# A change to a kernel

A Trainium2 kernel in Tile. Each change is traced through the code before it is run; then its result is given, and at the end why.

## The inputs

From the reference program:

~~~python
D_MODEL = 1024
BATCH = 1
SEQ = 256
DEPTH = 1
CTX_LEN = 256
GRID_W = 64
POOL_WINDOWS = (2, 4, 8, 16)
POOL_GROUPS = len(POOL_WINDOWS)
POOL_GROUP_DIM = 128
POOL_WIDTH = POOL_GROUPS * POOL_GROUP_DIM
GLA_HEADS = 4
GLA_DK = D_MODEL // 2
GLA_DV = D_MODEL
GLA_HK = GLA_DK // GLA_HEADS
GLA_HV = GLA_DV // GLA_HEADS
GLA_GATE_RANK = 16
GLA_GATE_NORMALIZER = 16.0
GLA_CHUNK = 64
N_BRANCHES = 2
IN_WIDTHS = (POOL_WIDTH, GLA_DK, GLA_DK, GLA_DV, GLA_DV, N_BRANCHES * D_MODEL, 2 * GLA_GATE_RANK)
IN_SPLITS = tuple(int(s) for s in np.cumsum(IN_WIDTHS)[:-1])
D_IN = int(sum(IN_WIDTHS))
N_GROUPS = 4
EXPERTS_PER_GROUP = 8
N_EXPERTS = N_GROUPS * EXPERTS_PER_GROUP
TOP_K_IN_GROUP = 2
D_EXPERT = D_MODEL // 2
MOD_CHUNKS = 6
EPS = 1e-6
DEPTH_2 = 2
CHUNK = 64
RMS_EPS = 1e-6
DN_WIDTH = D_MODEL // 2
DN_DHEAD = 128
DN_HEADS = DN_WIDTH // DN_DHEAD
DN_CONV = 4
SA_WIDTH = D_MODEL // 4
SA_DHEAD = 64
SA_HEADS = SA_WIDTH // SA_DHEAD
SA_DKV = SA_DHEAD
IDX_HEADS = 4
def setup_inputs(seed=0):
    out = dict(first_inputs(seed))
    for name, value in second_inputs(seed + 1).items():
        if name != "x":
            out[name + "_2"] = value
    return out
def setup_inputs(seed=0):
    import zlib
    import numpy as np
    out = dict(_drawn_inputs(seed))
    spreads = {}
    factors = {'router_grp_b': 8.0,
     'router_exp_b': 4.342,
     'hg_lb_2': 8.0,
     'hg_norm_2': 10.397,
     'gla_onorm_g': 2.914,
     'dn_norm_2': 5.892,
     'g_ffn_post_2': 3.044}
    for name, (base, spread) in spreads.items():
        noise = np.random.default_rng([zlib.crc32(name.encode()), seed]).standard_normal(out[name].shape)
        drawn = base * np.exp(spread * noise) if base else spread * noise
        out[name] = jnp.asarray(drawn.astype(out[name].dtype))
    for name, factor in factors.items():
        out[name] = (out[name] * factor).astype(out[name].dtype)
    return out
~~~

## The kernel

This version passes the check below. Parts that the changes do not touch are left out, as marked.

~~~python
import contextlib
import itertools
import numpy as _np
import concourse.bass as bass
import concourse.tile as tile
from concourse import mybir
F32 = mybir.dt.float32
F32R = mybir.dt.float32r
BF16 = mybir.dt.bfloat16
I32 = mybir.dt.int32
AF = mybir.ActivationFunctionType
OP = mybir.AluOpType
AX = mybir.AxisListType
P = 128
S = 256
D = 1024
KJ = D // P
EPS = 1e-6
BIG = 3.0e38
N_EXP = 32
CAP = 64
D_FF = 2816
def _consts():
# ... lines 24 to 47 left out
    return names, _np.concatenate([_np.asarray(c[n], _np.float32) for n in names], axis=1)
# ... lines 49 to 53 left out
class K:
    stages = ("b1", "moe", "b2")
    def __init__(self, tc, ins, out, dbg=None):
        self.tc, self.nc, self.i, self.out, self.dbg = tc, tc.nc, ins, out, dbg or {}
# ... lines 58 to 60 left out
    def c(self, name):
        k = _CI[name]
        t, k = ((self.cst, k) if k < N_CONST1 else (self.cstb, k - N_CONST1) if k < N_CONST2
                else (self.cst2, k - N_CONST2))
        return t[:, k * P:(k + 1) * P]
    def wtile(self):
        return self.wst.tile([P, 2048], F32, name="w", tag="w")
# ... lines 68 to 79 left out
    def bk(self, user="dense"):
        return self.bank(next(self.rings[user]))
# ... lines 82 to 85 left out
    def level(self, k, order=None):
        tc = self.tc
        kept = tc.cur_priority
        tc.cur_priority = self.levels.get(k, self.base + 40000 * (order or self.now).index(k))
# ... lines 90 to 92 left out
    def rsq(self, v, scale=1.0, tag=""):
        V, pool = self.nc.vector, self.sml
        n = v.shape[-1]
        k2 = -_np.sign(scale) * (abs(scale) / 2) ** (1 / 3)
# ... lines 97 to 99 left out
        V.tensor_scalar(t.bitcast(I32), v.bitcast(I32), 1, None, op0=OP.logical_shift_right)
        magic = 0x5F3759DF + int(_np.log2(abs(k1)) * 2 ** 23) - 2 ** 31
        V.tensor_scalar(y.bitcast(I32), t.bitcast(I32), -1, magic, op0=OP.mult, op1=OP.add)
        def vy2():
            if n == 1:
                V.tensor_scalar(t, y, y, v, op0=OP.mult, op1=OP.mult)
            else:
                V.tensor_tensor(t, y, y, op=OP.mult)
                V.tensor_tensor(t, t, v, op=OP.mult)
        vy2()
        V.scalar_tensor_tensor(t, t, float(-10 / 3 * k1 ** 2), t, op0=OP.add, op1=OP.mult)
        V.scalar_tensor_tensor(y, t, float(5 * k1 ** 4), y, op0=OP.add, op1=OP.mult)
        vy2()
# ... lines 113 to 119 stand in the diff
        v = self.sml.tile([P, 1], F32, name="pv", tag=f"pv{tag}", bufs=2)
        for n in range(2):
            self.square(x[:, n * 512:(n + 1) * 512], ss[:, n:n + 1])
        self.nc.vector.tensor_scalar(v, ss[:, 0:1], ss[:, 1:2], D * EPS, op0=OP.add, op1=OP.add)
        return v
    normed0, first = None, []
    def diag(self, r, first=None):
        dg = self.sml.tile([P, P], F32, name="dg", tag="dg", bufs=2)
        ins = self.nc.vector.tensor_scalar(dg, self.c("ident"), r, None, op0=OP.mult).ins
        if first in self.hold:
            self.normed0 = ins
        return dg
    hold = (1,)
    def split(self, hi, lo, src):
        self.nc.scalar.copy(hi, src)
        with self.tc.issue_after(self.normed0) if self.normed0 else contextlib.nullcontext():
            self.nc.vector.tensor_sub(lo, src, hi.bitcast(F32))
    def hl(self, shape):
        hi = self.spl.tile([P, 1024], F32R, name="whi", tag="whi")
        lo = self.spl.tile([P, 1024], F32R, name="wlo", tag="wlo")
        n = shape[0] * shape[1]
        return [t[:, :n].rearrange("p (j c) -> p j c", j=shape[0]) for t in (hi, lo)]
    def mm(self, out, l, r, start=True, stop=True):
        return self.nc.tensor.matmul(out, l, r, start=start, stop=stop, skip_group_check=True)
# ... lines 144 to 147 left out
    def dense(self, view, pieces, X, evac, tokens=False, blocks=((0, P), (P, P)), apart=False, slot="w"):
        width = sum(n for _, n in pieces)
        kj = view.shape[1]
        w = self.slot(self.first.pop() if self.first else slot)[:, :kj * width].rearrange("p (j c) -> p j c", j=kj)
# ... lines 152 to 155 left out
        if not isinstance(X, list):
            X = [X]
        accs = [self.bk() for _ in X]
        def mms(a, xh, xl, hi, lo, j0):
            for n in range(2):
                for j in range(4):
                    k = j0 + j
                    first, last = k == 0 and n == 0, k == kj - 1
                    if tokens:
                        ts = slice(n * P, (n + 1) * P)
                        self.mm3(a[:, n * S:n * S + width], xh[:, k, ts], xl[:, k, ts], hi[:, j, :], lo[:, j, :],
                                 first, last)
                    else:
                        s0, m = blocks[n]
                        self.mm3(a[:m, n * S:(n + 1) * S], hi[:, j, s0:s0 + m], lo[:, j, s0:s0 + m],
                                 xh[:, k, :], xl[:, k, :], first, last)
        parts = []
        for j0 in range(0, kj, 4):
            hi, lo = self.hl((4, width))
            self.split(hi, lo, w[:, j0:j0 + 4, :])
            if apart:
                parts.append((hi, lo, j0))
            else:
                for a, (xh, xl) in zip(accs, X):
                    mms(a, xh, xl, hi, lo, j0)
        if apart:
            for a, (xh, xl) in zip(accs, X):
                for p in parts:
                    mms(a, xh, xl, *p)
        evac(*(a.rearrange("p (n t) -> p n t", n=2)[:, :, :width if tokens else S] for a in accs))
    def build(self):
        tc, nc = self.tc, self.nc
        with (tc.tile_pool(name="const", bufs=1) as self.cp,
              tc.tile_pool(name="spl", bufs=2) as self.spl,
              tc.tile_pool(name="sml", bufs=1) as self.sml,
              tc.tile_pool(name="wst", bufs=2) as self.wst,
              tc.tile_pool(name="ps", bufs=1, space=bass.MemoryType.PSUM) as self.psA):
# ... lines 193 to 222 left out
        return self.p8.tile([P, 2048], dt, name=name, tag=tag, bufs=self.n8[tag])
    def block1(self):
        tc = self.tc
        with (tc.tile_pool(name="p8", bufs=1) as self.p8,
              tc.tile_pool(name="b1c", bufs=1) as self.b1p):
            self.ring(dense=(0, 1, 2), h0=(3, 4), h1=(5, 6), la=(3, 4, 5, 6), mod=(7,), out=(3, 4, 5, 6), pre=(0, 1, 2))
            with tc.tile_pool(name="g1", bufs=1) as self.gp:
                oh, ol = self.mixer1()
            with tc.tile_pool(name="mx", bufs=1) as self.mx:
# ... lines 232 to 235 left out
    def mod_tile(self, ci, j, ps, w, sm_):
        wv = self.i["w_mod"][0].rearrange("(p j) c -> p j c", j=KJ)
# ... lines 238 to 241 left out
        ps = self.bk("pre")
# ... lines 243 to 249 left out
        V = self.nc.vector
# ... lines 251 to 262 left out
    def mixer1(self):
        nc, i, gp, bp = self.nc, self.i, self.gp, self.b1p
        V = nc.vector
# ... lines 266 to 268 left out
        with L("start"):
# ... lines 270 to 283 left out
            wv = i["w_in"][0].rearrange("(p j) c -> p j c", j=KJ)
# ... lines 285 to 332 left out
            A, B = T("A", (2, KJ)), T("B", (2, KJ))
# ... lines 334 to 340 left out
            CX = []
# ... lines 342 to 357 left out
                nc.tensor.transpose(ps[:, :16], rows, self.c("ident")[:16, :16])
                V.tensor_copy(col, ps[:, :16])
        C, X = CX
# ... lines 361 to 405 left out
        yh, yl = (T(n, (4, S), F32R) for n in ("yh", "yl"))
        pw = T("pw", (4, P))
# ... lines 408 to 430 left out
        self.g2b = bp.tile([P, D], F32, name="g2b")
        AB2 = bp.tile([P, 2, KJ], F32, name="AB2")
        self.A2, self.B2 = AB2[:, 0, :], AB2[:, 1, :]
# ... lines 434 to 453 left out
            self.mod_tile(ci, j, md["ps"], self.wtile(), sm_)
# ... lines 455 to 475 left out
        with L("end"):
            oh, ol = (h3(self.t8(n, "V", F32R)) for n in ("oh", "ol"))
# ... lines 478 to 490 left out
    def mixer1_out(self, oh, ol):
        nc, i = self.nc, self.i
        V = nc.vector
        h3 = lambda t: t.rearrange("p (j t) -> p j t", t=S)
        gates = self.gates
        with self.level("end", self.order1):
# ... lines 497 to 509 left out
            wv = i["w_o"][0].rearrange("(j p) c -> p j c", p=P)
            ys = [[self.bk("out") for n in range(2)] for t in range(2)]
            def mm(t, k, hi, lo):
                ts = slice(t * P, (t + 1) * P)
                for n in range(2):
                    cs = slice(n * 512, (n + 1) * 512)
                    self.last_mm = self.mm3(ys[t][n], mh[:, k, ts], ml[:, k, ts], hi[:, 0, cs], lo[:, 0, cs], k == 0, k == KJ - 1).ins
# ... lines 517 to 531 left out
            for t in range(2):
# ... lines 533 to 535 left out
                for n in range(2):
                    cs = slice(n * 512, (n + 1) * 512)
# ... lines 538 to 541 left out
        V = nc.vector
        ps = self.bk("la")
# ... lines 544 to 546 left out
        nc.scalar.activation(tmp, ps, AF.Abs, bias=b)
        V.tensor_scalar(la, ps, b, 0.0, op0=OP.add, op1=OP.min)
# ... lines 549 to 551 left out
        V.tensor_tensor(la, la, tmp, op=OP.subtract)
        G["la"][h, d] = la
    def gla_head(self, h, G):
        nc, T = self.nc, G["T"]
        V = nc.vector
        bk = lambda: self.bk(f"h{h % 2}")
# ... lines 558 to 561 left out
        for d in range(2):
# ... lines 563 to 566 left out
            last = c3(p[:, S:])[:, :, 63:64]
# ... lines 568 to 574 left out
            else:
                V.tensor_tensor(rem, p, la, op=OP.subtract)
                cum = p[:, :S]
                V.tensor_tensor(c3(cum), lb, c3(rem[:, S:]), op=OP.subtract)
            qe, ke = T("qe", (S,), tag="qk", bufs=8), T("ke", (S,), tag="qk", bufs=8)
            nc.scalar.activation(rem, rem, AF.Exp, scale=1.0 / 16)
            V.tensor_tensor(rem, rem, kh.rearrange("p w t -> p (w t)"), op=OP.mult)
            nc.scalar.activation(qe, cum, AF.Exp, scale=1.0 / 16)
            V.tensor_tensor(qe, qe, qh, op=OP.mult)
            nc.scalar.activation(ke, cum, AF.Exp, scale=-1.0 / 16)
            V.tensor_tensor(ke, ke, kh[:, 1, :], op=OP.mult)
            qd.append(qe)
            ki.append(ke)
            ps = bk()
            for t in range(4):
                nc.tensor.transpose(ps[:, t * P:(t + 1) * P], rem[:, t * P:(t + 1) * P], self.c("ident"))
            kr = T("krN", (512,), bufs=3)
            nc.scalar.copy(kr, ps)
# ... lines 593 to 596 left out
            nc.scalar.copy(s, ps[:, :S])
            order = (0, 1, 2, 3) if d == 0 else (3, 2, 1, 0)
            for n in order:
                st[d][n] = s
                if n == order[-1]:
                    break
                ps = bk()
                r = slice(64 * (n % 2), 64 * (n % 2) + 64)
# ... lines 605 to 609 left out
        for d in range(2):
            ps = bk()
            for t in range(2):
                ts = slice(t * P, (t + 1) * P)
# ... lines 614 to 617 left out
            V.copy_predicated(w(s), self.c(("tri", "trit")[d]).bitcast(I32)[:, None, :].to_broadcast([P, 2, P]),
                              w(ps[:, :S]))
            sc.append(s)
        V.tensor_tensor(sc[0], sc[0], sc[1], op=OP.add)
        ps = bk()
        for t in range(2):
            o = ps[:, t * S:(t + 1) * S]
            self.mm(o, sc[0][:, t * P:(t + 1) * P], vx[:, t, hs], True, False)
            for n in (2 * t, 2 * t + 1):
                r = slice(64 * (n % 2), 64 * (n % 2) + 64)
# ... lines 628 to 634 left out
        for t in range(2):
            V.scalar_tensor_tensor(sg[:, t, hs], ps[:, t * S:(t + 1) * S], y[:, t:t + 1], sg[:, t, hs],
                                   op0=OP.mult, op1=OP.mult)
    ahead = "SKmmmmmmVVCCXXwwx"
    ending = "SKmmmmmmVVCCXXSKmmmmmmV"
    n_mw = 6
    def mw(self, tag):
        return self.mx.tile([P, 2048], F32, name="mw", tag="mw", bufs=self.n_mw)
    def moe_setup(self):
        nc, i, mx = self.nc, self.i, self.mx
# ... lines 645 to 652 stand in the diff
                        self.wparts.append([wv[k][e0 + q, :, :, c * 256:(c + 1) * 256] for q in range(2)])
                else:
                    for j0 in (0, nj):
                        for q in range(2):
                            self.wparts.append([wv[k][e0 + q, :, j0:j0 + nj, :]])
        self.wparts.insert(-4, None)
        self.wready, self.wnext = [], 0
        full = len(self.wparts) // len(self.ahead) - 1
        self.wtags = itertools.chain(self.ahead * full, self.ending)
        self.vec2_load(mx)
        self.xh, self.xl = (mx.tile([P, 2, D], F32R, name=n) for n in ("xnh", "xnl"))
    def router(self):
        V = self.nc.vector
        ps = self.bk("pre")
        for j in range(KJ):
            self.mm(ps[:, :36], self.B2[:, j:j + 1].to_broadcast([P, P]), self.rw[:, j, :], j == 0, j == KJ - 1)
        V.tensor_tensor(self.rb, ps[:, :36], self.rb, op=OP.add)
        V.tensor_tensor(self.rw, self.rw, self.A2[:, :, None].to_broadcast([P, KJ, 36]), op=OP.mult)
    def wfetch(self, n=1, after=None):
        for _ in range(n):
            if self.wnext < len(self.wparts):
                src = self.wparts[self.wnext]
                self.wnext += 1
                w = self.slot(next(self.wtags))
                if src is None:
                    self.rows = w.rearrange("p (k c) -> p k c", k=2)
                    for k, r in enumerate((self.i["final_norm_g"][None, :], self.i["g_mix_pre_2"][0:1, :])):
                        self.load(self.rows[:, k, :], r.to_broadcast([P, D]))
                    self.nc.vector.tensor_tensor(self.rows[:, 1, :], self.rows[:, 0, :], self.rows[:, 1, :], op=OP.mult)
                    continue
                w = w.rearrange("p (q j c) -> p q j c", q=len(src), j=src[0].shape[1])
                with self.tc.issue_after(after) if after else contextlib.nullcontext():
                    for q, v in enumerate(src):
                        self.load(w[:, q], v)
                self.wready.append(w[:, 0] if len(src) == 1 else w)
    def moe(self):
        tc, nc, mx = self.tc, self.nc, self.mx
        self.phase()
        self.ring(pre=(0, 1, 2, 7), acc=(3, 4, 5, 6))
        self.wfetch(len(self.ahead) - 1 - self.wnext, self.last_load)
        xh, xl = self.xh, self.xl
        cw = mx.tile([P, 2, N_EXP], F32, name="cw")
        pos = mx.tile([P, 2, N_EXP], F32, name="pos")
        ovw = mx.tile([P, 2, N_EXP], F32, name="ovw")
        cnt = mx.tile([1, 1], I32, name="cnt")
        ohs = self.route(xh, xl, cw, pos, ovw, cnt)
        self.wfetch(1)
        self.experts(xh, xl, cw, pos, ovw, cnt, ohs)
        self.finish()
    def route(self, xh, xl, cw, pos, ovw, cnt):
        tc, nc, mx = self.tc, self.nc, self.mx
        V = nc.vector
        def tl(name, *shape):
            return mx.tile([P, *shape], F32, name=name, tag=name, bufs=2)
        sel = mx.tile([P, 2, N_EXP], F32, name="sel")
        late = []
        xTs = mx.tile([P, KJ, S], F32, name="xT", tag="xg")
        self.iota1 = mx.tile([P, CAP], F32, name="iota1")
        V.tensor_scalar(self.iota1, self.c("iota")[:, :CAP], 1.0, None, op0=OP.add)
        self.accs = [[self.bk("acc") for n in range(2)] for t in range(2)]
        rs, pl = [], []
        for t in range(2):
            x = self.x[:, t, :]
            xT = xTs[:, :, t * P:(t + 1) * P]
            rs.append(self.rsq(self.sums(x, "r"), D ** 0.5, "r"))
            for j0 in (0, 4):
                ps = self.bk("pre")
                with tc.issue_after(self.last_mm):
                    for j in range(4):
                        nc.tensor.transpose(ps[:, j * P:(j + 1) * P], x.rearrange("p (f j) -> p j f", j=KJ)[:, j0 + j, :],
                                            self.c("ident"))
                nc.scalar.copy(xT[:, j0:j0 + 4, :], ps.rearrange("p (j t) -> p j t", j=4))
            ps = self.bk("pre")
            pl.append(ps)
            for j in range(KJ):
                self.mm(ps[:, :36], xT[:, j, :], self.rw[:, j, :], j == 0, j == KJ - 1)
            with tc.issue_after(self.last_mm):
                for n in range(2):
                    self.mm(self.accs[t][n], self.c("ident"), x[:, n * 512:(n + 1) * 512], True, False)
        for t in range(2):
            r, ps = rs[t], pl[t]
            with tc.issue_after(self.x_done) if not t else contextlib.nullcontext():
# ... lines 735 to 737 left out
                gt, gr, mk, em, top, mr = (tl(n, w) for n, w in (("gt", 8), ("gr", 8), ("mk", 4), ("em", N_EXP), ("top", 8),
                                                                 ("mr", N_EXP)))
# ... lines 740 to 745 left out
                V.tensor_tensor(em.rearrange("p (g e) -> p g e", g=4), lg[:, 8:].rearrange("p (g e) -> p g e", g=4),
                                mk[:, :, None].to_broadcast([P, 4, 8]), op=OP.add)
                V.max(top, em)
                V.memset(top[:, 2:], BIG)
                V.match_replace(mr, top, em, -BIG)
                V.tensor_scalar(sel[:, t, :], mr, -0.5 * BIG, None, op0=OP.is_lt)
                ps = self.bk("pre")
                if t:
                    self.mm(ps[:, :N_EXP], self.c("ones"), sel[:, 0, :], True, False)
                self.mm(ps[:, :N_EXP], self.c("sfull"), sel[:, t, :], t == 0, True)
                V.scalar_tensor_tensor(pos[:, t, :], ps[:, :N_EXP], 1.0, sel[:, t, :], op0=OP.add, op1=OP.mult)
                late.append((lg, gt, gm, em, top))
# ... lines 758 to 766 stand in the diff
        ps = self.bk("pre")
        self.mm(ps[:1, :1], oc, self.c("ones")[:, :1])
        V.tensor_copy(cnt, ps[:1, :1])
        for t in range(2):
            lg, gt, gm, em, top = late[t]
            V.tensor_scalar(gm, gt[:, 0:1], -1.0, None, op0=OP.mult)
            ge, gs, es, tm = (tl(n, w) for n, w in (("ge", 4), ("gs", 1), ("es", 1), ("tm", 1)))
            nc.scalar.activation(ge, lg[:, :4], AF.Exp, bias=gm, accum_out=gs)
            V.tensor_scalar(tm, top[:, 0:1], -1.0, None, op0=OP.mult)
            nc.scalar.activation(em, em, AF.Exp, bias=tm)
# ... lines 777 to 779 left out
            V.tensor_scalar(cw[:, t, :], em, es, None, op0=OP.mult)
        V.tensor_tensor(ovw, over, cw, op=OP.mult)
        self.dump("cw", cw)
        self.dump("posm", pos)
        return ohs
    def one_hot(self, g, t, pos):
        o = self.mx.tile([P, S], F32R, name="oh", tag="oh", bufs=2)
        self.last_oh = self.nc.vector.tensor_tensor(
            o.rearrange("p (e s) -> p e s", e=4), self.iota1[:, None, :].to_broadcast([P, 4, CAP]),
            pos[:, t, 4 * g:4 * g + 4, None].to_broadcast([P, 4, CAP]), op=OP.is_equal).ins
        return o
    def spill(self, cnt, *a):
        n = self.nc.values_load(cnt[0:1, 0:1], min_val=0, max_val=2 * S)
        with self.tc.If(n > 0):
            self.overflow(*a)
    def overflow(self, xh, xl, ovw):
        tc, nc, i = self.tc, self.nc, self.i
        V = nc.vector
        f4 = lambda tag: self.spl.tile([P, 1024], F32R, name=tag, tag=tag).bitcast(F32)
        tl = lambda name, w: self.mx.tile([P, w], F32, name=name)
        hT = self.mx.tile([P, KJ, S], F32, name="hT", tag="xg")
        for j in range(KJ):
# ... lines 802 to 808 stand in the diff
        V.memset(cnt, 0.0)
        with tc.For_i(0, N_EXP, 1) as e:
            for t in range(2):
                V.scalar_tensor_tensor(m, self.c("iota")[:, :N_EXP], cnt, ovw[:, t, :],
                                       op0=OP.is_equal, op1=OP.mult, accum_out=col[:, t:t + 1])
            hid = f4("wlo").rearrange("p (f t) -> p f t", f=4)
            for f in range(4):
                ps = self.bk("pre")
                for k, n in enumerate(("moe_w1", "moe_w3")):
                    v = i[n][0].rearrange("e (p j) c -> e p j c", j=KJ)
                    w = f4("whi").rearrange("p (j c) -> p j c", j=KJ)
                    self.load(w, v[bass.ds(e, 1), :, :, f * P:(f + 1) * P].rearrange("e p j c -> (e p) j c"))
                    for j in range(KJ):
                        self.mm(ps[:, k * S:(k + 1) * S], w[:, j, :], hT[:, j, :], j == 0, j == KJ - 1)
                nc.scalar.activation(hid[:, f, :], ps[:, :S], AF.Silu)
                V.tensor_tensor(hid[:, f, :], hid[:, f, :], ps[:, S:], op=OP.mult)
            v = i["moe_w2"][0].rearrange("e (f p) c -> e p f c", p=P)
            for n in range(2):
                cs = slice(n * 512, (n + 1) * 512)
                pss = [self.bk("pre") for _ in range(2)]
                for f in range(0, 4, 2):
                    w = f4("whi").rearrange("p (f c) -> p f c", f=2)
                    self.load(w, v[bass.ds(e, 1), :, f:f + 2, cs].rearrange("e p f c -> (e p) f c"))
                    for t in range(2):
                        for q in range(2):
                            self.mm(pss[t], hid[:, f + q, t * P:(t + 1) * P], w[:, q, :], f + q == 0, f + q == 3)
                for t in range(2):
                    o = f4("whi")[:, :512]
                    V.scalar_tensor_tensor(o, pss[t], col[:, t:t + 1], self.g2b[:, cs], op0=OP.mult, op1=OP.mult)
# ... lines 838 to 938 stand in the diff
            col = lambda k: [self.sml.tile([P, 2], F32, name=k, tag=k, bufs=2) for _ in range(2)]
            self.s1, self.s2 = col("ps1"), col("ps2")
        for t in range(2):
            self.nc.vector.tensor_tensor(self.x[:, t, cs], self.accs[t][n], self.rows[:, 1, cs], op=OP.mult)
        for t in range(2):
            self.square(self.accs[t][n], self.s1[t][:, n:n + 1])
    def finish(self):
        nc = self.nc
        self.tail = []
        for t in range(2):
            for j0 in (0, 4):
                ps = self.bank((0, 1, 2, 7)[2 * t + j0 // 4])
                for j in range(4):
                    nc.tensor.transpose(ps[:, j * P:(j + 1) * P],
                                        self.x[:, t, :].rearrange("p (f j) -> p j f", j=KJ)[:, j0 + j, :], self.c("ident"))
                self.tail.append((t, j0, ps))
        for t in range(2):
            for n in range(2):
                cs = slice(n * 512, (n + 1) * 512)
                nc.vector.tensor_tensor(self.x[:, t, cs], self.accs[t][n], self.rows[:, 0, cs], op=OP.mult)
                self.square(self.x[:, t, cs], self.s2[t][:, n:n + 1])
    def tail_factors(self, t):
        V = self.nc.vector
        a, b = self.s1[t], self.s2[t]
        V.tensor_scalar(a[:, 0:1], a[:, 0:1], a[:, 1:2], D * EPS, op0=OP.add, op1=OP.add)
        V.tensor_scalar(b[:, 0:1], b[:, 0:1], b[:, 1:2], None, op0=OP.add)
        V.scalar_tensor_tensor(b[:, 0:1], a[:, 0:1], EPS, b[:, 0:1], op0=OP.mult, op1=OP.add)
        return self.rsq(b[:, 0:1], D ** 0.5, "s")
    def scale_x(self):
        for t in range(2):
            r = self.rsq(self.s1[t][:, 0:1], D ** 0.5, "r")
            for n in range(2):
                cs = slice(n * 512, (n + 1) * 512)
                with self.tc.issue_after(self.normed0) if self.normed0 else contextlib.nullcontext():
                    self.nc.vector.tensor_scalar(self.x[:, t, cs], self.x[:, t, cs], r, None, op0=OP.mult)
    order = ("gates v1 z1 v0 chunks cq q1 hg q0 bq cf inv out z0 sp1 rest sp0 k0 ci qi k1 cg").split()
    emit = ("k0 k1 qi bq sp0 ci inv v1 v0 q1 q0 rest cq z0 z1 chunks cg sp1 hg").split()
    banks = dict(dense=(0, 1), delta=(2, 3, 4), hgrn=(5, 6), sparse=(7,), out=(0, 1, 6, 7), pre=(2, 3))
    plain, lates = 1, (5, 6)
    order2, emit2 = order, emit
    def vec2_load(self, tp):
        i, gq = self.i, self.nc.gpsimd.dma_start
        self.rows2 = []
        for l in range(2):
# ... lines 983 to 993 left out
            gq(al0[:, :4], i["dn_a_log_2"][l:l + 1, :].to_broadcast([P, 4]))
            gq(al0[:, 4:], i["dn_dt_bias_2"][l:l + 1, :].to_broadcast([P, 4]))
            self.rows2.append((rows, fr, al0))
    def vec2(self):
        nc, i, vp = self.nc, self.i, self.v2p
        self.v2 = []
        for l in range(2):
            v = {}
            rows, fr, al0 = self.rows2[l]
            ps = self.bk("pre")
            nc.tensor.transpose(ps[:, :54], rows, self.c("ident")[:54, :54])
            for q in range(2):
                nc.tensor.transpose(ps[:, 64 + 66 * q:130 + 66 * q], fr[q], self.c("ident")[:66, :66])
            col = vp.tile([P, 54], F32, name=f"col{l}")
            nc.scalar.copy(col, ps[:, :54])
# ... lines 1009 to 1018 left out
            if l == 0:
                e = vp.tile([P, 2, 2], F32, name="lbe")
                m = vp.tile([P, 2], F32, name="lbm")
                hl = col[:, 50:54].rearrange("p (l n) -> p l n", l=2)
# ... lines 1023 to 1038 left out
    def post_norm(self, t, ys, g):
        V = self.nc.vector
# ... lines 1041 to 1048 left out
        for n in range(2):
            cs = slice(n * 512, (n + 1) * 512)
            V.scalar_tensor_tensor(self.x[:, t, cs], pg[:, cs], r, self.x[:, t, cs], op0=OP.mult, op1=OP.add)
    def pre_norm(self, t, g, hu):
        xg = self.tmp("xg")
        for n in range(2):
            cs = slice(n * 512, (n + 1) * 512)
            self.nc.vector.tensor_tensor(xg[:, cs], self.x[:, t, cs], g[:, cs], op=OP.mult)
        self.norm_T(t, xg, hu)
    def norm_T(self, t, xg, hu):
        nc = self.nc
        xj = xg.rearrange("p (f j) -> p j f", j=KJ)
        for j0 in (0, 4):
            ps = self.bk("pre")
            for j in range(4):
                nc.tensor.transpose(ps[:, j * P:(j + 1) * P], xj[:, j0 + j, :], self.c("ident"))
# ... lines 1065 to 1068 left out
        nc, V = self.nc, self.nc.vector
        ts = slice(t * P, (t + 1) * P)
        ps = self.bk("pre")
        self.mm(ps[:, :P], self.c("ones"), self.diag(r, t))
        nc.scalar.copy(rb[:, ts], ps[:, :P])
        os = self.spl.tile([P, 1024], F32R, name="whi", tag="whi").bitcast(F32).rearrange("p (j t) -> p j t", j=KJ)
        for j0 in (0, 4):
# ... lines 1076 to 1085 left out
    def dense32(self, w, view, pieces, X, evac, blocks=((0, P), (P, P))):
        width = sum(n for _, n in pieces)
# ... lines 1088 to 1114 left out
                with tc.tile_pool(name="pre", bufs=1) as pp:
# ... lines 1116 to 1166 left out
    def down(self, view, order, dh, dl, post, l, pre, ln, late_):
        order = list(order)
        g = self.row(post, l)
        gn = self.row(pre, ln) if ln < 2 else None
        ys = [[self.bk("out") for n in range(2)] for t in range(2)]
        def mm(t, k, hi, lo):
            ts = slice(t * P, (t + 1) * P)
            for n in range(2):
                cs = slice(n * 512, (n + 1) * 512)
                self.mm3(ys[t][n], dh[:, k, ts], dl[:, k, ts], hi[:, 0, cs], lo[:, 0, cs],
                         k == order[0], k == order[-1])
# ... lines 1178 to 1208 left out
    def conv(self, out, ps, taps, raw=None):
# ... lines 1210 to 1219 left out
    def mixer(self, l, mp, hh, hl, hu, rb):
        nc, v = self.nc, self.v2[l]
        V = nc.vector
# ... lines 1223 to 1228 left out
        X = (hh, hl)
        other = "AB"[self.side == "A"]
        wv = self.i["w_in_2"][l].rearrange("(p j) c -> p j c", j=KJ)
        ident = self.c("ident")
# ... lines 1233 to 1277 left out
        oh, ol = (self.big(n, other) for n in ("oh", "ol"))
# ... lines 1279 to 1315 left out
        nc, V = self.nc, self.nc.vector
# ... lines 1317 to 1324 left out
        nc.scalar.activation(gb, gb, AF.Ln, bias=1.0)
        V.scalar_tensor_tensor(ga, ga, 0.0, gb, op0=OP.max, op1=OP.add)
        V.scalar_tensor_tensor(ga, ga, -1.0, v["a"][:, None, :].to_broadcast([P, 2, 4]), op0=OP.mult, op1=OP.mult)
        nc.scalar.activation(bt, baN[:, :, :4], AF.Exp, scale=-1.0)
        V.tensor_scalar(bt, bt, 1.0, None, op0=OP.add)
        V.reciprocal(bt, bt)
        ps = self.bk("delta")
# ... lines 1332 to 1359 left out
        ps = self.bk("delta")
# ... lines 1361 to 1365 left out
    def delta_inverse(self, T, kT, gt):
        nc, V = self.nc, self.nc.vector
        ident = self.c("ident")
        hv = lambda a: a.rearrange("p (h c) -> p h c", h=4)
        E = gt["E"]
        ps = self.sumsq(T, kT)
# ... lines 1372 to 1422 left out
    def delta_rest(self, T, qkv, gt, dn):
        nc, V = self.nc, self.nc.vector
        ident = self.c("ident")
# ... lines 1426 to 1430 left out
        rs = self.rsq(dn["ss"], 0.5)
# ... lines 1432 to 1454 left out
        ps = self.sumsq(T, qT)
# ... lines 1456 to 1475 left out
        V = nc.vector
# ... lines 1477 to 1515 left out
    def delta_out(self, t, T, v, o_, sz, oh, ol):
        nc, V = self.nc, self.nc.vector
        ss = T("doss", (4,), bufs=2)
        for h in range(4):
            scr = T("dscr", (P,), BF16, bufs=2)
# ... lines 1521 to 1526 left out
        ps = self.bk("delta")
        for h in range(4):
            nc.tensor.transpose(ps[:, h * P:(h + 1) * P], o_[:, t, h, :], self.c("ident"))
# ... lines 1530 to 1534 left out
    def sparse(self, t, T, bq, kk2, vN, qi, ki2, wi, oh, ol):
        nc = self.nc
        V = nc.vector
# ... lines 1538 to 1557 left out
        for _ in range(8):
# ... lines 1559 to 1563 left out
        mx, sm_ = T("mx", (4, 1), bufs=2), T("smx", (4, 1), bufs=2)
        V.tensor_reduce(mx, rl, axis=AX.X, op=OP.max, negate=True)
# ... lines 1566 to 1571 left out
        for kt in range(t + 1):
            ps = self.bk("sparse")
            for h in range(4):
                nc.tensor.transpose(ps[:, h * P:(h + 1) * P], rl[:, h, kt * P:(kt + 1) * P], self.c("ident"))
            PT = T("PT", (4, P), bufs=2)
# ... lines 1577 to 1586 left out
    def hgrn_gates(self, T, v, cf):
        nc, V = self.nc, self.nc.vector
        fl = lambda a: a.rearrange("p n t -> p (n t)")
        kk, B = T("hk", (2, S)), T("hB", (2, S))
        with self.tc.issue_after(self.table):
            nc.scalar.activation(cf, cf, AF.Exp, scale=-1.0)
        nc.scalar.activation(cf, cf, AF.Ln, bias=1.0)
        nc.scalar.activation(cf, cf, AF.Exp, scale=-1.0)
# ... lines 1595 to 1598 left out
        V.tensor_tensor_scan(fl(B), self.m1, fl(cf), 0.0, op0=OP.mult, op1=OP.add)
        return kk, B
    def hgrn(self, T, v, hg, cq, sg, ci, oh, ol):
        nc = self.nc
        V = nc.vector
        fl = lambda a: a.rearrange("p n t -> p (n t)")
        ck = lambda a: a.rearrange("p n (c t) -> p n c t", t=64)
        kk, B = hg
        h2 = lambda name: T(name, (2, S), tag="h2", bufs=6)
        A = [T(f"hA{t}", (4, P)) for t in range(2)]
        for t in range(2):
            nc.gpsimd.memset(A[t], 0.0)
        last = ck(B)[:, :, :, 63:64]
# ... lines 1612 to 1643 left out
        V.tensor_tensor(ck(ke), last.to_broadcast([P, 2, 4, 64]), ck(B), op=OP.subtract)
# ... lines 1645 to 1647 left out
        V.tensor_tensor(qs, qs, cq, op=OP.mult)
# ... lines 1649 to 1674 left out
        ps = self.bk("hgrn")
# ... lines 1676 to 1683 left out
        ps = self.bk("hgrn")
# ... lines 1685 to 1695 left out
def _build(tc, ins, out, dbg=None):
# ... lines 1697 to 1712 left out
~~~

## The check

Each version is built for the chip and then run in the instruction-level simulator with its race detector on. The run must end, and the outputs must be finite and agree with the reference within bounds. A version can fail by a data race, a semaphore race, a deadlock, NaN or inf, wrong values, a read of memory that it has not written, or a refusal by the build. The simulator fills memory that was never written with NaN and refuses most reads of bytes that still belong to an earlier tile. Tile gives a tile its slot at its first write; tiles of one tag take their slots in the order in which the code first writes them, while other ready work may be reordered; a deadlock over slots is found when the kernel is built.

## Change 1, to the kernel above

~~~diff
--- before.py
+++ after.py
@@ -113,7 +113,7 @@
         V.scalar_tensor_tensor(y, t, float(-3 * k2 ** 2), y, op0=OP.add, op1=OP.mult)
         return y
     def square(self, x, out):
-        scr = self.sml.tile([P, 512], BF16, name="pscr", tag="pscr", bufs=2)
+        scr = self.sml.tile([P, 512], BF16, name="pscr", tag="pscr", bufs=1)
         self.nc.scalar.activation(scr[:, :x.shape[-1]], x, AF.Square, accum_out=out)
     def sums(self, x, tag):
         ss = self.sml.tile([P, 2], F32, name="pss", tag=f"pss{tag}", bufs=2)
@@ -645,8 +645,11 @@
         V = nc.vector
         wv = {k: i[f"moe_{k}"][0].rearrange("e (p j) c -> e p j c", p=P) for k in ("w1", "w3", "w2")}
         self.wparts = []
-        for e0 in range(0, N_EXP, 2):
+        for n in range(N_EXP // 2 + 1):
             for k in ("w1", "w3", "w2"):
+                e0 = 2 * n if k != "w2" else 2 * n - 2
+                if not 0 <= e0 < N_EXP:
+                    continue
                 nj = 4 if k != "w2" else 2
                 if k == "w2" and e0 == N_EXP - 2:
                     for c in range(4):
@@ -758,9 +761,14 @@
         ohs = [self.one_hot(0, t, pos) for t in range(2)]
         for t in range(2):
             x = self.x[:, t, :]
-            nc.scalar.mul(xh[:, t, :], x, rs[t])
-            with tc.issue_after(self.last_oh if t else self.x_done):
-                V.scalar_tensor_tensor(xl[:, t, :], x, rs[t], xh[:, t, :].bitcast(F32), op0=OP.mult, op1=OP.subtract)
+            xj, hj, lj = (x.rearrange("p (f j) -> p j f", j=KJ),
+                          *(a[:, t, :].rearrange("p (j f) -> p j f", j=KJ) for a in (xh, xl)))
+            for j0 in (0, 4):
+                js = slice(j0, j0 + 4)
+                nc.scalar.mul(hj[:, js, :], xj[:, js, :], rs[t])
+                with tc.issue_after(self.last_oh if t else self.x_done):
+                    V.scalar_tensor_tensor(lj[:, js, :], xj[:, js, :], rs[t], hj[:, js, :].bitcast(F32),
+                                           op0=OP.mult, op1=OP.subtract)
         over, oc = mx.tile([P, 2, N_EXP], F32, name="over"), tl("oc", 1)
         V.tensor_scalar(over, pos, float(CAP + 1), None, op0=OP.is_ge)
         V.tensor_reduce(oc, over, axis=AX.XY, op=OP.add)
@@ -802,7 +810,7 @@
             ps = self.bk("pre")
             for t in range(2):
                 for x in (xh, xl):
-                    self.mm(ps[:, t * P:(t + 1) * P], x[:, t, :].rearrange("p (f j) -> p j f", j=KJ)[:, j, :].bitcast(F32),
+                    self.mm(ps[:, t * P:(t + 1) * P], x[:, t, j * P:(j + 1) * P].bitcast(F32),
                             self.c("ident"), x is xh, x is xl)
             V.tensor_scalar(hT[:, j, :], ps[:, :S], self.A2[:, j:j + 1], self.B2[:, j:j + 1], op0=OP.mult, op1=OP.add)
         cnt, col, m = tl("e", 1), tl("ocol", 2), tl("om", N_EXP)
@@ -838,101 +846,124 @@
                     self.mm(self.accs[t][n], self.c("ident"), o, False, False)
             V.tensor_scalar(cnt, cnt, 1.0, None, op0=OP.add)
     def experts(self, xh, xl, cw, pos, ovw, cnt, oh):
-        tc, nc, mx = self.tc, self.nc, self.mx
-        V = nc.vector
-        A, B = self.A2, self.B2
-        accs = self.accs
-        for g in range(8):
-            if g:
-                oh = [self.one_hot(g, t, pos) for t in range(2)]
-            xg = mx.tile([P, KJ, S], F32, name="xg", tag="xg")
-            for j0 in range(0, KJ, 2):
-                ps = self.bk("pre")
-                for j in range(2):
-                    k = 0
-                    for x in (xh, xl):
-                        for t in range(2):
-                            self.mm(ps[:, j * S:(j + 1) * S], x[:, t, :].rearrange("p (f j) -> p j f", j=KJ)[:, j0 + j, :], oh[t],
-                                    k == 0, k == 3)
-                            k += 1
-                V.tensor_scalar(xg[:, j0, :], ps[:, :S], A[:, j0:j0 + 1], B[:, j0:j0 + 1], op0=OP.mult, op1=OP.add)
-                nc.scalar.activation(xg[:, j0 + 1, :], ps[:, S:], AF.Identity, scale=A[:, j0 + 1:j0 + 2],
-                                     bias=B[:, j0 + 1:j0 + 2])
-            for pr in range(2):
-                e0 = 4 * g + 2 * pr
-                h = []
-                for _ in range(2):
-                    ps = self.bk("pre")
-                    for j0 in (0, 4):
-                        ws = [self.wready.pop(0) for q in range(2)]
-                        for j in range(4):
-                            for q in range(2):
-                                s = (2 * pr + q) * 64
-                                self.mm(ps[64 * q:64 * q + 64, :], xg[:, j0 + j, s:s + 64], ws[q][:, j, :],
-                                        j0 + j == 0, j0 + j == KJ - 1)
-                        self.wfetch(2)
-                    h.append(ps)
-                sh = self.spl.tile([P, 1024], F32R, name="whi", tag="whi").bitcast(F32)
-                hid, PT = sh[:, :512], mx.tile([P, S], F32R, name="PT", tag="PT", bufs=2)
-                self.silu = nc.scalar.activation(hid, h[0], AF.Silu).ins
-                V.tensor_tensor(hid, hid, h[1], op=OP.mult)
-                ps = self.bk("pre")
-                ssl = slice(pr * P, (pr + 1) * P)
-                for t in range(2):
-                    nc.tensor.transpose(ps[:, t * P:(t + 1) * P], oh[t].bitcast(F32)[:, ssl], self.c("ident"))
-                for t in range(2):
-                    self.mm(ps[:, S:S + 2], oh[t].bitcast(F32)[:, ssl], cw[:, t, e0:e0 + 2], t == 0, t == 1)
-                nc.scalar.copy(PT, ps[:, :S])
-                pw = mx.tile([P, 1], F32, name="pw", tag="pw", bufs=2)
-                for q in range(2):
-                    r = slice(64 * q, 64 * q + 64)
-                    V.tensor_copy(pw[r, :], ps[r, S + q:S + q + 1])
-                ps = self.bk("pre")
-                for j in range(4):
-                    nc.tensor.transpose(ps[:, j * P:(j + 1) * P], hid.rearrange("s (p j) -> s j p", j=4)[:, j, :],
-                                        self.c("ident"))
-                hT = sh[:, 512:].rearrange("p (j s) -> p j s", j=4)
-                nc.scalar.copy(hT, ps.rearrange("p (j s) -> p j s", j=4))
-                last = e0 == N_EXP - 2
-                width = 256 if last else 512
-                ys = [self.bk("pre") for _ in range(D // width)]
-                yh, yl = self.hl((1, D))
-                def w2(c, j, q, w):
-                    self.mm(ys[c][64 * q:64 * q + 64, :width], hT[:, j, 64 * q:64 * q + 64], w, j == 0, j == 3)
-                def add(c):
-                    cs = slice(c * width, (c + 1) * width)
-                    n, o = divmod(c * width, 512)
-                    yg = sh[:, o if last else n * 512:][:, :width]
-                    V.scalar_tensor_tensor(yg, ys[c][:, :width], pw, self.g2b[:, cs], op0=OP.mult, op1=OP.mult)
-                    self.split(yh[:, 0, cs], yl[:, 0, cs], yg)
-                    for t in range(2):
-                        for y in (yh, yl):
-                            self.mm(accs[t][n][:, o:o + width], PT[:, t * P:(t + 1) * P], y[:, 0, cs], False,
-                                    last and y is yl)
-                if last:
-                    for c in range(4):
-                        w = self.wready.pop(0)
-                        for j in range(4):
-                            for q in range(2):
-                                w2(c, j, q, w[:, q, j, :])
-                        add(c)
-                        if c % 2:
-                            self.gains(c // 2)
-                    continue
-                for h_ in range(2):
-                    ws = [self.wready.pop(0) for q in range(2)]
-                    for n in range(2):
-                        for j in range(2):
-                            for q in range(2):
-                                w2(n, 2 * h_ + j, q, ws[q][:, j, n * 512:(n + 1) * 512])
-                    self.wfetch(2)
-                for n in range(2):
-                    add(n)
-            if g == 1:
+        tc = self.tc
+        n = N_EXP // 2
+        pair, before = None, None
+        for k in range(n + 1):
+            if k < n:
+                g, pr = divmod(k, 2)
+                if not pr:
+                    if g:
+                        oh = [self.one_hot(g, t, pos) for t in range(2)]
+                    xg = self.gather(xh, xl, oh)
+                pair = self.up(pr, xg, [self.weighted(k, t, oh[t], cw) for t in range(2)])
+            if before:
+                if k == n:
+                    self.down_last(*before)
+                else:
+                    ys = self.down2(*before)
+            if k < n:
+                self.turn(*pair)
+            if before and k < n:
+                for c in range(2):
+                    self.add(c, 512, ys[c], *before)
+            before = pair
+            if k == 4:
                 with tc.issue_after(self.silu):
                     self.vec2()
-            if g == 3:
+            if k == 7:
                 self.spill(cnt, xh, xl, ovw)
+    def weighted(self, k, t, oh, cw):
+        o = self.mx.tile([P, P], F32, name="ohw", tag="ohw", bufs=2)
+        two = lambda a: a.rearrange("p (e s) -> p e s", e=2)
+        self.nc.vector.tensor_tensor(two(o), two(oh[:, (k % 2) * P:(k % 2 + 1) * P].bitcast(F32)),
+                                     cw[:, t, 2 * k:2 * k + 2, None].to_broadcast([P, 2, CAP]), op=OP.mult)
+        return o
+    def gather(self, xh, xl, oh):
+        nc, V = self.nc, self.nc.vector
+        A, B = self.A2, self.B2
+        xg = self.mx.tile([P, KJ, S], F32, name="xg", tag="xg")
+        for j0 in range(0, KJ, 2):
+            ps = self.bk("pre")
+            for j in range(2):
+                k = 0
+                for x in (xh, xl):
+                    for t in range(2):
+                        self.mm(ps[:, j * S:(j + 1) * S], x[:, t, (j0 + j) * P:(j0 + j + 1) * P], oh[t], k == 0, k == 3)
+                        k += 1
+            V.tensor_scalar(xg[:, j0, :], ps[:, :S], A[:, j0:j0 + 1], B[:, j0:j0 + 1], op0=OP.mult, op1=OP.add)
+            nc.scalar.activation(xg[:, j0 + 1, :], ps[:, S:], AF.Identity, scale=A[:, j0 + 1:j0 + 2],
+                                 bias=B[:, j0 + 1:j0 + 2])
+        return xg
+    def up(self, pr, xg, ohw):
+        nc, V, mx = self.nc, self.nc.vector, self.mx
+        h = []
+        for _ in range(2):
+            ps = self.bk("pre")
+            for j0 in (0, 4):
+                ws = [self.wready.pop(0) for q in range(2)]
+                for j in range(4):
+                    for q in range(2):
+                        s = (2 * pr + q) * 64
+                        self.mm(ps[64 * q:64 * q + 64, :], xg[:, j0 + j, s:s + 64], ws[q][:, j, :],
+                                j0 + j == 0, j0 + j == KJ - 1)
+                self.wfetch(2)
+            h.append(ps)
+        sh = self.spl.tile([P, 1024], F32R, name="whi", tag="whi").bitcast(F32)
+        hid = sh[:, :512]
+        self.silu = nc.scalar.activation(hid, h[0], AF.Silu).ins
+        V.tensor_tensor(hid, hid, h[1], op=OP.mult)
+        PT = mx.tile([P, S], F32R, name="PT", tag="PT", bufs=2)
+        pw = mx.tile([P, 1], F32, name="pw", tag="pw", bufs=2)
+        return sh, PT, pw, ohw
+    def turn(self, sh, PT, pw, ohw):
+        nc, V = self.nc, self.nc.vector
+        ps = self.bk("pre")
+        for j in range(4):
+            nc.tensor.transpose(ps[:, j * P:(j + 1) * P], sh[:, :512].rearrange("s (p j) -> s j p", j=4)[:, j, :],
+                                self.c("ident"))
+        nc.scalar.copy(sh[:, 512:].rearrange("p (j s) -> p j s", j=4), ps.rearrange("p (j s) -> p j s", j=4))
+        ps = self.bk("pre")
+        for t in range(2):
+            nc.tensor.transpose(ps[:, t * P:(t + 1) * P], ohw[t], self.c("ident"))
+        V.tensor_scalar(PT, ps[:, :S], 0.0, None, op0=OP.is_gt)
+        V.tensor_reduce(pw, ps[:, :S], axis=AX.X, op=OP.add)
+    def w2(self, ps, hT, j, q, w):
+        self.mm(ps[64 * q:64 * q + 64, :w.shape[-1]], hT[:, j, 64 * q:64 * q + 64], w, j == 0, j == 3)
+    def down2(self, sh, PT, pw, ohw):
+        hT = sh[:, 512:].rearrange("p (j s) -> p j s", j=4)
+        ys = [self.bk("pre") for _ in range(2)]
+        ws = [self.wready.pop(0) for _ in range(4)]
+        for n in range(2):
+            for j in range(4):
+                for q in range(2):
+                    self.w2(ys[n], hT, j, q, ws[2 * (j // 2) + q][:, j % 2, n * 512:(n + 1) * 512])
+        self.wfetch(4)
+        return ys
+    def add(self, c, width, ps, sh, PT, pw, ohw, last=False):
+        cs = slice(c * width, (c + 1) * width)
+        n, o = divmod(c * width, 512)
+        yg = sh[:, o if last else n * 512:][:, :width]
+        self.nc.vector.scalar_tensor_tensor(yg, ps[:, :width], pw, self.g2b[:, cs], op0=OP.mult, op1=OP.mult)
+        if c == 0:
+            self.yhl = [self.spl.tile([P, 1024], F32R, name="wlo", tag="wlo") for _ in range(2)]
+        yh, yl = (a[:, cs] for a in self.yhl)
+        self.split(yh, yl, yg)
+        for t in range(2):
+            for y in (yh, yl):
+                self.mm(self.accs[t][n][:, o:o + width], PT[:, t * P:(t + 1) * P], y, False, last and y is yl)
+    def down_last(self, *pair):
+        sh = pair[0]
+        hT = sh[:, 512:].rearrange("p (j s) -> p j s", j=4)
+        for c in range(4):
+            ps = self.bk("pre")
+            w = self.wready.pop(0)
+            for j in range(4):
+                for q in range(2):
+                    self.w2(ps, hT, j, q, w[:, q, j, :])
+            self.add(c, 256, ps, *pair, last=True)
+            if c % 2:
+                self.gains(c // 2)
     def gains(self, n):
         cs = slice(n * 512, (n + 1) * 512)
         if n == 0:
~~~

### Trace

1. The hunks, in order.
- `square`: tag `pscr` goes from two slots to one.
- `moe_setup`: `wparts` is emitted with each pair's `w2` one step later.
- `route`: `xh`/`xl` are stored in `(j f)` order, in two halves per `t`.
- `overflow`: reads `x[:, t, j*P:(j+1)*P]`.
- `experts`: becomes a one-pair software pipeline with `weighted`, `gather`, `up`, `turn`, `w2`, `down2`, `add`, `down_last`. New tag `ohw` (2 slots of 512 B). `yh`/`yl` both use tag `wlo`. `PT` and `pw` come from a transposed weighted one-hot. `vec2` moves to k=4 and `spill` to k=7.

2. `pscr`. Can one slot race? `scr` is written by `nc.scalar.activation(scr..., accum_out=out)` and no printed line reads it. Successive writers are all on ScalarE, whose queue the Trainium skill (PSUM page) calls strict FIFO, and Tile adds the release wait. It closes. SBUF: minus 1024 B in `sml`, plus 2×128×4 = 1024 B in `mx`, net zero.

3. `wparts` order. n=0 gives w1(0), w3(0), with w2 at e0=-2 skipped: indices 0-7. n=1 gives w1(2), w3(2), w2(0): 8-19. n=15 gives 176-187. n=16 skips e0=32 for w1 and w3, and gives the four column parts of w2(30). Total 8 + 15·12 + 4 = 192, with `None` inserted at 188 making 193. `full` = 193//17 - 1 = 10, and 170 + 23 = 193 tags, so the chain does not run dry.
   Consumption: `up(0)` pops 8. k=1: `up(1)` pops 8, then `down2` pops 4, which are w2(0). k=16: `down_last` pops four. The orders agree.
   Inside `down2`, parts run (j0=0,q0),(0,q1),(2,q0),(2,q1), and `ws[2 * (j // 2) + q][:, j % 2]` selects exactly those.

4. Weight slots. Does any fetch wait for a slot released only by work depending on it? Seventeen parts are ahead. After each pop, `wfetch` asks for as many as were popped, so part i reuses the slot of part i-17, already read in code. In the ending the distance is 14: part 184 (`S`) reuses 170. Fetches 187 and 188 are written in `up(14)` at 172 consumed; 188 is the third `m`, reusing 174, a w2(26) part read by `down2` later in k=14. That read needs `hT` of pair 13 and parts up to 175, neither depending on 188. The `rows` multiply waits on its DMA while other vector work may be scheduled first. Parts 189-192 reuse 175, 176, 177 and 178, all read by k=15 without needing 189 on. `rows` is set before `gains`. No cycle.

5. `xh`/`xl` layout. Writer: `hj[:, j, f] = xj[:, j, f]`, where `xj` is `p (f j) -> p j f`. Thus `xh[:, t, j*128+f]` holds x at f·8+j. The old reader took view `[:, j0+j, :]`; `gather` takes `(j0 + j) * P:(j0 + j + 1) * P`, the same 128 elements. `overflow` likewise. Halves js=0..3 and 4..7 cover all 1024 columns, so no byte stays unwritten. The bitcast `hj` slice has equal element size, and outputs remain F32R written by ScalarE and VectorE. Closed.

6. One-hot and weights. `oh` columns are four experts × 64. For pair k, slice `(k % 2) * P` is experts 2k and 2k+1, matching `cw[:, t, 2 * k:2 * k + 2]`. `cw` is finished in `route`. After transposing, row s holds the weight at the one token with that slot. The sum over 256 columns is that weight, zero for an empty slot, as before. `PT` = (value > 0). Could a selected weight underflow to 0 and lose `PT`? Then `pw` for the row is 0 too, so the contribution was zero anyway. Softmax weights are not negative. Both VectorE ops have one PSUM input and SBUF outputs, which the Trainium skill's PSUM page allows.

7. `ohw`, `PT`, `pw` lifetimes. Two `ohw` are written before `up(k)` and read by `turn(k)`, before the next two: two slots suffice. `PT(k)` and `pw(k)` are first written in `turn(k)`, last read in `add` during k+1; `turn(k+1)` precedes that, so two live, and `turn(k+2)` follows it. Two slots suffice.

8. `sh` (`whi`, two slots). `up(k+1)` takes its `sh` while `sh(k)` is live; `up(k+2)` comes after `add` of k. Content: `turn` reads cols 0-511 and writes 512-1023. `add` c=0 overwrites 0-511 after the transposes; c=1 overwrites `hT` after `down2` read it. In `down_last`, `o` is 0 or 256, so `yg` stays under 512 and `hT` survives all four chunks. `yhl` takes both `wlo` slots at c=0, hi written before lo, and later pairs wait for its matmuls.

9. `spill` at k=7 now runs with `sh(7)` live: is one `whi` slot enough for `overflow`? Each `w` is read by its matmuls before the next `w`; `o` is written after the `w` readers and consumed by accumulation before the next. Never do two need to coexist, and slots come from a free pool, so one suffices. `hid` needs one `wlo`; `yhl` of pair 6 is finished. `hT` shares `xg`, whose last reader `up(7)` is earlier. No `pre` bank is live, since `turn(7)` and `add` of pair 6 are complete in code.

10. PSUM ring of four. A middle trip with odd k: h0,h1 = a,b; ys = c,d; `turn` reuses a,b after Silu and multiply; `add` frees c,d. The next gather's first banks c,d are free by then. Every tile waits only on earlier code. Start flags: `w2` and `up` write partition halves 0-63 and 64-127, separate quadrants, each started at its own first j. `accs` stay start=False throughout. k=16: `ps` is read by `add` before its bank recurs.

11. Control flow at the ends. k=0 has `before` None, so no `down2` or `add`. k=16 runs only `down_last(*before)` with pair 15, whose `turn` ran at k=15. `self.silu` is set before k=4. Signatures match the four-element tuple. `down2` does not collide with the printed `down`; methods in omitted lines cannot be checked.

12. Weighing: every tag, index and bank closes. The riskiest access is `overflow`'s use of `whi` with `sh(7)` held, closed by its strictly one-at-a-time `f4("whi")` tiles. The forecast is that the version should pass, with residual doubt over slot handling inside the conditional loop.

Verdict before the run: it passes the check (chance of passing: 82 in 100).

### Result

The version deadlocked.

~~~text
DeadlockException: Deadlock detected!
Tile oh_5222 (needed by I-5223, InstTensorTensor from kernel.py::795) is waiting for a slot of tag 'oh' (without tag= or offset=, a tile's tag is its name) of pool 'mx' (bufs=2); all of that tag's slots are held by oh_4950, oh_4952.
Tile ohw_5110 (needed by I-5111, InstTensorTensor from kernel.py::879) is waiting for a slot of tag 'ohw' (without tag= or offset=, a tile's tag is its name) of pool 'mx' (bufs=2); all of that tag's slots are held by ohw_4999, ohw_5001.
Tile whi_4818 (needed by I-4748, BassTileConditionalBlock from kernel.py::801) is waiting for a slot of tag 'whi' (without tag= or offset=, a tile's tag is its name) of pool 'spl' (bufs=2); only 1 of that tag's slots is held (by whi_4676), but this control-flow block can't start until as many are free as its body uses.
Tile mw_5012 (needed by I-5013, InstDMACopy from kernel.py::75) is waiting for a slot of tag 'mw' (without tag= or offset=, a tile's tag is its name) of pool 'mx' (bufs=6); all of that tag's slots are held by mw_4563, mw_4674, mw_4699, mw_4701, mw_4703, mw_4705.
Tile w8_5014 (needed by I-5015, InstDMACopy from kernel.py::75) is waiting for a slot of tag 'V' of pool 'p8' (bufs=2); all of that tag's slots are held by w8_4588, w8_4590.
Tile w8_5026 (needed by I-5027, InstDMACopy from kernel.py::75) is waiting for a slot of tag 'C' of pool 'p8' (bufs=2); all of that tag's slots are held by w8_4592, w8_4594.
Tile w8_5039 (needed by I-5040, InstDMACopy from kernel.py::75) is waiting for a slot of tag 'X' of pool 'p8' (bufs=2); all of that tag's slots are held by w8_4636, w8_4638.
Tile w_5051 (needed by I-5052, InstDMACopy from kernel.py::75) is waiting for a slot of tag 'w' (without tag= or offset=, a tile's tag is its name) of pool 'wst' (bufs=2); all of that tag's slots are held by w_4648, w_4650.
[cut]
~~~

## Trying a fix

The conditional block I-4748 wants more `whi` slots than are free, although only whi_4676 is held. In `overflow` every `w` and every `o` is a new `f4("whi")`, so the body claims both slots; step 9 counted one. Calling `spill` at k=7 leaves `sh` of pair 7 live until `add` at k=8. That `add` needs `down2`, whose `pre` banks, like the `xg` of `gather`, come after the block's in code. Hence the cycle; the `oh`, `ohw` and weight waits appear downstream, and the message is cut. No later k helps, as one `sh` always crosses the step. The body must need one `whi` at most. `wlo` is wholly free after pair 6's `add`, so swapping the tags serves, without draining the pipeline.

~~~diff
--- before.py
+++ after.py
@@ -820,10 +820,10 @@
                 V.scalar_tensor_tensor(m, self.c("iota")[:, :N_EXP], cnt, ovw[:, t, :],
                                        op0=OP.is_equal, op1=OP.mult, accum_out=col[:, t:t + 1])
-            hid = f4("wlo").rearrange("p (f t) -> p f t", f=4)
+            hid = f4("whi").rearrange("p (f t) -> p f t", f=4)
             for f in range(4):
                 ps = self.bk("pre")
                 for k, n in enumerate(("moe_w1", "moe_w3")):
                     v = i[n][0].rearrange("e (p j) c -> e p j c", j=KJ)
-                    w = f4("whi").rearrange("p (j c) -> p j c", j=KJ)
+                    w = f4("wlo").rearrange("p (j c) -> p j c", j=KJ)
                     self.load(w, v[bass.ds(e, 1), :, :, f * P:(f + 1) * P].rearrange("e p j c -> (e p) j c"))
                     for j in range(KJ):
@@ -836,5 +836,5 @@
                 pss = [self.bk("pre") for _ in range(2)]
                 for f in range(0, 4, 2):
-                    w = f4("whi").rearrange("p (f c) -> p f c", f=2)
+                    w = f4("wlo").rearrange("p (f c) -> p f c", f=2)
                     self.load(w, v[bass.ds(e, 1), :, f:f + 2, cs].rearrange("e p f c -> (e p) f c"))
                     for t in range(2):
@@ -842,5 +842,5 @@
                             self.mm(pss[t], hid[:, f + q, t * P:(t + 1) * P], w[:, q, :], f + q == 0, f + q == 3)
                 for t in range(2):
-                    o = f4("whi")[:, :512]
+                    o = f4("wlo")[:, :512]
                     V.scalar_tensor_tensor(o, pss[t], col[:, t:t + 1], self.g2b[:, cs], op0=OP.mult, op1=OP.mult)
                     self.mm(self.accs[t][n], self.c("ident"), o, False, False)
~~~

The body then holds one `whi` for `hid`, beside pair 7's `sh`, and up to two `wlo` for `w` and `o`. Pair 6 frees both `wlo` before the block, and pair 7 takes them only after `down2`. Both tags have equal shape, dtype and two slots, so the space total is unchanged. The remaining risk is a second wait that this deadlock hid, in the later pairs or at the shortened ending of the weight slots. Chance of passing: 83 in 100.

The patched version passed the check.

The pass confirms that with one `whi` for `hid` and `wlo` for `w` and `o` the block starts beside pair 7's `sh`; the patched version was not run on a chip. The patch cures the fault for the check and gives up no part of the change. The reason in "No later k helps, as one `sh` always crosses the step" is false at k=16, where nothing crosses it; a `spill` there would still not help, as `gains` has read `accs` by then. That the `pre` banks follow code order rests on the left-out `bank`. The printed lines close the same cycle: `split` in pair 7's `add` reads `sh` into `wlo` tiles, which come after the block's `hid` in the order of that tag.

## Why change 1 failed

The deciding rule is in the message: a Tile `If` block is ordered as one unit, and the slots that its body takes for tiles first written in it must be free before it starts. A tile whose release is written after the block can therefore close a cycle. The kernel before the change finished each pair before `if g == 3:` reached `spill`, so no `sh` was live there.

On a chip. The build stops while the instructions are being ordered, so no program exists and nothing reaches a chip.

The trace in hindsight. Step 9 went wrong. It asked the right question, whether one `whi` slot is enough with `sh(7)` live, and closed it with "Never do two need to coexist, and slots come from a free pool, so one suffices." That is an argument about tiles taken one at a time, and the block is not admitted that way.

Step 12's "every tag, index and bank closes" is false for `whi`, and it repeated step 9's closure as the line that protects the riskiest access. The counts in steps 3 and 4 hold, but step 4's "No cycle" covered only the weight tags.

To carry over. When a tile stays live across a Tile control-flow block, check for each tag with tiles first written in the block that as many slots as those tiles use can be free before it starts, without counting a slot whose release depends on the block. A holder that stays live across the block is harmless while enough other slots of its tag remain.
